# A change to a kernel

A Trainium2 kernel in Tile for eight cores. Each change is traced through the code before it is run; then its result is given, and at the end why.

## The inputs

From the reference program:

~~~python
D_MODEL = 1024
BATCH = 1
SEQ = 256
DEPTH = 2
HEAD_DIM = 64
NSA_HEADS = 8
NSA_KV_GROUPS = 2
NSA_CMP_BLOCK = 32
NSA_CMP_STRIDE = 16
NSA_CMP_HIDDEN = 128
NSA_SEL_BLOCK = 64
NSA_TOP_N = 16
NSA_WINDOW = 512
MOBA_HEADS = 8
MOBA_BLOCK = 256
MOBA_TOP_K = 3
GLA_HEADS = 4
GLA_DK = D_MODEL // (2 * GLA_HEADS)
GLA_DV = D_MODEL // GLA_HEADS
GLA_GATE_RANK = 16
GLA_TAU = 16.0
GLA_CHUNK = 64
Q_BLOCK = 32
LN_EPS = 1e-5
DEEPNORM_ALPHA = (2.0 * DEPTH) ** 0.25
DEEPNORM_BETA = (8.0 * DEPTH) ** -0.25
NEG = -1e30
FORCE_BONUS = 1e4
NSA_W = NSA_HEADS * HEAD_DIM
NSA_KV_W = NSA_KV_GROUPS * HEAD_DIM
MOBA_W = MOBA_HEADS * HEAD_DIM
MIX_W = NSA_W + MOBA_W
EVEN_SPLITS = (NSA_W, 6 * NSA_KV_W, 3 * NSA_HEADS, NSA_W, MOBA_W, MOBA_W, MOBA_W, MOBA_W)
EVEN_IN = sum(EVEN_SPLITS)
ODD_SPLITS = (GLA_HEADS * GLA_DK, GLA_HEADS * GLA_DK, GLA_HEADS * GLA_DV, GLA_GATE_RANK, GLA_HEADS * GLA_DV)
ODD_IN = sum(ODD_SPLITS)
kernel_name = "nsa_moba_gla_deepnorm_hybrid"
def setup_float32(seed: int = 0) -> dict:
    key = jax.random.key(0)
    ks = jax.random.split(key, 16)
    NE = (DEPTH + 1) // 2
    NO = DEPTH // 2
    f32 = jnp.float32
    def nrm(k, shape, scale):
        return jax.random.normal(k, shape, f32) * scale
    L, hd, HID = NSA_CMP_BLOCK, HEAD_DIM, NSA_CMP_HIDDEN
    return {
        "x": jax.random.normal(ks[0], (BATCH, SEQ, D_MODEL), f32),
        "ev_w_in": nrm(ks[1], (NE, D_MODEL, EVEN_IN), D_MODEL ** -0.5),
        "ev_cmp_pos": nrm(ks[2], (NE, 2, L, hd), 0.02),
        "ev_cmp_w1": nrm(ks[3], (NE, 2, L * hd, HID), (L * hd) ** -0.5),
        "ev_cmp_b1": nrm(ks[4], (NE, 2, HID), 0.01),
        "ev_cmp_w2": nrm(ks[5], (NE, 2, HID, hd), HID ** -0.5),
        "ev_w_out": nrm(ks[6], (NE, MIX_W, D_MODEL), DEEPNORM_BETA * MIX_W ** -0.5),
        "ev_ln_g": 1.0 + nrm(ks[7], (NE, D_MODEL), 0.01),
        "ev_ln_b": nrm(ks[8], (NE, D_MODEL), 0.01),
        "od_w_in": nrm(ks[9], (NO, D_MODEL, ODD_IN), D_MODEL ** -0.5),
        "od_gate_w2": nrm(ks[10], (NO, GLA_GATE_RANK, GLA_HEADS * GLA_DK), GLA_GATE_RANK ** -0.5),
        "od_gate_b": nrm(ks[11], (NO, GLA_HEADS * GLA_DK), 0.1),
        "od_gn_g": 1.0 + nrm(ks[12], (NO, GLA_HEADS * GLA_DV), 0.01),
        "od_w_out": nrm(ks[13], (NO, GLA_HEADS * GLA_DV, D_MODEL), DEEPNORM_BETA * (GLA_HEADS * GLA_DV) ** -0.5),
        "od_ln_g": 1.0 + nrm(ks[14], (NO, D_MODEL), 0.01),
        "od_ln_b": nrm(ks[15], (NO, D_MODEL), 0.01),
    }
def setup_float32(seed=0):
    import zlib
    import numpy as np
    out = dict(_drawn_inputs(seed))
    spreads = {}
    factors = {'ev_cmp_pos': 31.076,
     'ev_cmp_b1': 60.023,
     'ev_ln_g': 15.048,
     'ev_ln_b': 33.942,
     'od_gate_w2': 2.695,
     'od_gate_b': 6.244,
     'od_gn_g': 200.0,
     'od_ln_g': 189.898,
     'od_ln_b': 189.284}
    for name, (base, spread) in spreads.items():
        noise = np.random.default_rng([zlib.crc32(name.encode()), seed]).standard_normal(out[name].shape)
        drawn = base * np.exp(spread * noise) if base else spread * noise
        out[name] = __import__('jax').numpy.asarray(drawn.astype(out[name].dtype))
    for name, factor in factors.items():
        out[name] = (out[name] * factor).astype(out[name].dtype)
    return out
def setup_inputs():
    return {k: jnp.asarray(v).astype(jnp.bfloat16) for k, v in setup_float32(0).items()}
~~~

## The kernel

This version passes the check below.

~~~python
import numpy as np
import ml_dtypes
from concourse import mybir
import concourse.bass as bass
BF = mybir.dt.bfloat16
F32 = mybir.dt.float32
ACTF = mybir.ActivationFunctionType
ALU = mybir.AluOpType
AX = mybir.AxisListType
GROUPS = [list(range(8))]
ET = mybir.EngineType
ALPHA = float(4.0 ** 0.25)
AL_HI = float(ml_dtypes.bfloat16(ALPHA))
AL_LO = float(ml_dtypes.bfloat16(ALPHA - AL_HI))
EPS = 1e-5
NEG = -1e30
def input_shard_spec():
    return {}
def _consts():
    bf = ml_dtypes.bfloat16
    p = np.arange(128)
    ident = np.eye(128, dtype=np.float32)
    dm = np.zeros((128, 416), np.float32)
    q, k = p[:, None], p[None, :]
    dm[:, 128:256] = k - (q + 128)
    dm[:, 0:128] = dm[:, 256:384] = np.where(k <= q, k - q, NEG)
    cend = 16 * np.arange(15)[None, :] + 31
    for t in range(2):
        qq = q + 128 * t
        dm[:, 384 + 16 * t:384 + 16 * t + 15] = np.where(cend <= qq, cend - qq, NEG)
    slope = np.stack([ident * 2.0 ** -(c + 1) for c in range(8)])
    cval = np.zeros((128, 2, 15), np.float32)
    for t in range(2):
        cval[:, t] = (cend <= (q + 128 * t))
    s, t = p[:, None], p[None, :]
    T = np.zeros((128, 9, 128), np.float32)
    for li, m in enumerate((64, 32, 16, 8, 4, 2, 1)):
        b0 = (t // (2 * m)) * (2 * m)
        second = (t - b0) >= m
        T[:, li] = np.where(second, (s >= b0 + m) & (s <= t), (s >= t + 1) & (s <= b0 + m - 1))
    T[:, 7] = (s <= t)
    T[:, 8] = (s > t)
    m64 = np.zeros((128, 2, 128), np.float32)
    m64[:, 0] = (s < 64) & (t >= 64)
    m64[:, 1] = ((s // 64) == (t // 64)) & ((s % 64) < 32) & ((t % 64) >= 32)
    md = np.zeros((128, 6, 32), np.float32)
    jl, il = (p % 32)[:, None], np.arange(32)[None, :]
    for li, m in enumerate((16, 8, 4, 2, 1)):
        md[:, li] = ((jl // (2 * m)) == (il // (2 * m))) & ((jl % (2 * m)) < m) & ((il % (2 * m)) >= m)
    md[:, 5] = jl == il
    bmask = ((p // 32)[:, None, None] == np.arange(4)[None, :, None]) * np.ones((1, 1, 32))
    rowm = ((p[:, None] % 32) == (p[None, :] % 32)) / 1024.0
    cb = np.concatenate([ident, dm, cval.reshape(128, -1), np.zeros((128, 2)),
                         m64.reshape(128, -1), md.reshape(128, -1), bmask.reshape(128, -1)], axis=1).astype(bf)
    ct = T.reshape(128, -1).astype(bf)
    eflag = np.stack([np.full((128, 1), float(c % 2), np.float32) for c in range(8)])
    return cb, ct, slope.astype(bf), rowm.astype(np.float32), eflag
def kernel(tc, ins, outs):
    with tc.manual_schedule(engines={ET.PE, ET.Activation, ET.DVE, ET.SP}):
        _body(tc, ins, outs)
def _body(tc, ins, outs):
    nc = tc.nc
    V, S, P, G, SP = nc.vector, nc.scalar, nc.tensor, nc.gpsimd, nc.sync
    cb_np, ct_np, slope_np, rowm_np, eflag_np = _consts()
    cb_d = nc.inline_tensor(cb_np, name="c_cb")
    ct_d = nc.inline_tensor(ct_np, name="c_ct")
    sl_d = nc.inline_tensor(slope_np, name="c_sl")
    rowm_d = nc.inline_tensor(rowm_np, name="c_rowm")
    ef_d = nc.inline_tensor(eflag_np, name="c_ef")
    w0 = ins["ev_w_in"][0].rearrange("(k p) n -> p k n", p=128)
    w1i = ins["od_w_in"][0].rearrange("(k p) n -> p k n", p=128)
    with tc.sbuf_pool(name="sb", bufs=1) as sb, tc.psum_pool(name="ps", bufs=7) as ps, tc.psum_pool(name="psw", bufs=1) as psw:
        def bank(name, dt=F32, parts=128):
            return ps.tile([parts, 512 if dt == F32 else 1024], dt, name=name, tag="bank")
        def T(shape, dt, name):
            return sb.tile(shape, dt, name=name)
        wrm = T([128, 512], BF, "wrm")
        V.memset(wrm[:], 0.0)
        wbank = psw.tile([128, 512], F32, name="wbank")
        def warm(n):
            for _ in range(n):
                P.matmul(wbank[:], lhsT=wrm[:, 0:128], rhs=wrm[:], start=True, stop=True)
        NB = cb_np.shape[1]
        cb = T([128, NB], BF, "cb")
        xs = T([128, 2, 1024], BF, "xs")
        S.dma_start(out=cb[:, 0:128], in_=cb_d[:, 0:128])
        for t in range(2):
            S.dma_start(out=xs[:, t, :], in_=ins["x"][0, 128 * t:128 * t + 128, :])
        S.dma_start(out=cb[:, 128:576], in_=cb_d[:, 128:576])
        pid = SP.partition_id()
        grp = SP.snap(pid // 4)
        ckv = SP.snap((pid % 4) // 2)
        par = SP.snap(pid % 2)
        hd2 = SP.snap(pid // 2)
        S.preload_act_table_set("exp_and_others")
        pid_g = G.partition_id()
        pid_v = V.partition_id()
        par_v = V.snap(pid_v % 2)
        grp_v = V.snap(pid_v // 4)
        par_g = G.snap(pid_g % 2)
        ident = cb[:, 0:128]
        dmask = cb[:, 128:544]
        cval = cb[:, 544:574].rearrange("p (t n) -> p t n", t=2)
        m64 = cb[:, 576:832].rearrange("p (l i) -> p l i", l=2)
        md = cb[:, 832:1024].rearrange("p (l i) -> p l i", l=6)
        bmask = cb[:, 1024:1152].rearrange("p (b i) -> p b i", b=4)
        WA = T([128, 8, 128], BF, "WA")
        WB = T([128, 8, 128], BF, "WB")
        WC = T([128, 8, 128], BF, "WC")
        WV = T([128, 8, 192], BF, "WV")
        WZ = T([128, 8, 128], BF, "WZ")
        W3 = T([128, 8, 3], BF, "W3")
        slI = T([128, 128], BF, "slI")
        cw1 = T([64, 32, 64], BF, "cw1")
        cw2 = T([64, 64], BF, "cw2")
        cpos = T([32, 64], BF, "cpos")
        cb1 = T([64, 1], BF, "cb1")
        def ldw(dst, base, off):
            SP.dma_start(out=dst, in_=w0[:, :, bass.ds(base + off * 64, 64)])
        SP.dma_start(out=WC[:, :, 0:64], in_=w0[:, :, bass.ds(512 + ckv * 128 + grp * 64, 64)])
        ldw(WA[:, :, 0:64], 1816, pid)
        ldw(WA[:, :, 64:128], 0, pid)
        ldw(WB[:, :, 0:64], 2328, pid)
        ldw(WB[:, :, 64:128], 512 + 256, grp)
        SP.dma_start(out=slI[:], in_=sl_d[bass.ds(pid, 1), :, :].rearrange("o p f -> (o p) f"))
        SP.dma_start(out=cpos[:], in_=ins["ev_cmp_pos"][0, bass.ds(ckv, 1), :, :].rearrange("o l d -> (o l) d"))
        SP.dma_start(out=cw1[:], in_=ins["ev_cmp_w1"][0, bass.ds(ckv, 1), :, bass.ds(par * 64, 64)].rearrange("o (l d) h -> d (o l) h", d=64))
        SP.dma_start(out=W3[:], in_=w0[:, :, bass.ds(1280 + pid * 3, 3)])
        ldw(WC[:, :, 64:128], 512 + 512, grp)
        SP.dma_start(out=cb1[:], in_=ins["ev_cmp_b1"][0, bass.ds(ckv, 1), bass.ds(par * 64, 64)].rearrange("o h -> h o"))
        SP.dma_start(out=cw2[:], in_=ins["ev_cmp_w2"][0, bass.ds(ckv, 1), bass.ds(par * 64, 64), :].rearrange("o h d -> (o h) d"))
        ldw(WZ[:, :, 0:64], 1304, pid)
        ldw(WZ[:, :, 64:128], 3352, pid)
        ldw(WV[:, :, 0:64], 2840, pid)
        ldw(WV[:, :, 64:128], 512 + 384, grp)
        cr = T([128, 2, 128], BF, "cr")
        cmine = T([128, 16], BF, "cmine")
        G.memset(cmine[:], 0.0)
        onesr = T([1, 128], BF, "onesr")
        G.memset(onesr[:], 1.0)
        ones_v = T([128, 128], BF, "ones_v")
        G.memset(ones_v[:], 1.0 / 256.0)
        epst = T([128, 1], F32, "epst")
        G.memset(epst[:], EPS)
        for a, val in enumerate((AL_HI, AL_LO)):
            G.tensor_scalar(out=cr[:, a, :], in0=ident, scalar1=val, scalar2=None, op0=ALU.mult)
        wo0 = T([128, 8, 1024], BF, "wo0")
        wo1 = T([128, 8, 1024], BF, "wo1")
        rowm = T([128, 128], F32, "rowm")
        lg = T([128, 2, 2, 256], BF, "lg")
        Wg = T([128, 8, 16], BF, "Wg")
        gw2 = T([16, 128], BF, "gw2")
        gb = T([1, 128], BF, "gb")
        ct = T([128, 9, 128], BF, "ct")
        Wk = T([128, 8, 128], BF, "Wk")
        Wq = T([128, 8, 128], BF, "Wq")
        Wv = T([128, 8, 256], BF, "Wv")
        Wz = T([128, 8, 256], BF, "Wz")
        gnr = T([2, 128], BF, "gnr")
        efl = T([128, 1], F32, "efl")
        def ldlg(L, pre):
            for i, nm in enumerate(("_ln_g", "_ln_b")):
                src = ins[pre + nm][0:1, :].rearrange("o (c n) -> (o c) n", c=4)
                SP.dma_start(out=lg[:, L, i, :], in_=src.unsqueeze(1).to_broadcast([4, 32, 256]))
        def loads_v():
            ldw(WV[:, :, 128:192], 512 + 640, grp)
            SP.dma_start(out=rowm[:], in_=rowm_d[:, :])
            wo0v = ins["ev_w_out"][0].rearrange("(a r p) n -> a p r n", a=2, p=64)
            for q in range(4):
                for a in range(2):
                    SP.dma_start(out=wo0[64 * a:64 * a + 64, 2 * q:2 * q + 2, :], in_=wo0v[a][:, 2 * q:2 * q + 2, :])
            ldlg(0, "ev")
        def loads_2():
            SP.dma_start(out=Wg[:], in_=w1i[:, :, 2048:2064])
            SP.dma_start(out=gw2[:], in_=ins["od_gate_w2"][0, :, bass.ds(hd2 * 128, 128)])
            SP.dma_start(out=gb[:], in_=ins["od_gate_b"][0:1, bass.ds(hd2 * 128, 128)])
            SP.dma_start(out=ct[:], in_=ct_d[:, :].rearrange("p (l t) -> p l t", l=9))
            SP.dma_start(out=gnr[:], in_=ins["od_gn_g"][0:1, bass.ds(hd2 * 256, 256)].rearrange("o (v p) -> (o v) p", p=128))
            SP.dma_start(out=efl[:], in_=ef_d[bass.ds(pid, 1), :, :].rearrange("o p f -> (o p) f"))
            SP.dma_start(out=Wk[:], in_=w1i[:, :, bass.ds(512 + hd2 * 128, 128)])
            SP.dma_start(out=Wq[:], in_=w1i[:, :, bass.ds(hd2 * 128, 128)])
        def loads_3():
            SP.dma_start(out=Wv[:], in_=w1i[:, :, bass.ds(1024 + hd2 * 256, 256)])
            SP.dma_start(out=cb[:, 576:NB], in_=cb_d[:, 576:NB])
            SP.dma_start(out=Wz[:], in_=w1i[:, :, bass.ds(2064 + hd2 * 256, 256)])
            wo1v = ins["od_w_out"][0].rearrange("(k p) n -> p k n", p=128)
            for q in range(4):
                SP.dma_start(out=wo1[:, 2 * q:2 * q + 2, :], in_=wo1v[:, 2 * q:2 * q + 2, :])
            ldlg(1, "od")
        def rsqrt(out, var, tmp, scale=1.0):
            S.activation(out=tmp, in_=var, func=ACTF.Ln, bias=epst[:], scale=scale)
            return S.activation(out=out, in_=tmp, func=ACTF.Exp, scale=-0.5)
        xT = T([128, 8, 256], BF, "xT")
        warm(7)
        for t in range(2):
            for k0_, k1_ in ((0, 5), (5, 8)):
                xp = bank(f"xp{t}{k0_}", BF)
                for k in range(k0_, k1_):
                    P.transpose(xp[:, 128 * (k - k0_):128 * (k - k0_) + 128], xs[:, t, 128 * k:128 * k + 128], ident)
                cp = V.tensor_copy if k0_ == 0 else S.copy
                cp(out=xT[:, k0_:k1_, 128 * t:128 * t + 128], in_=xp[:, 0:128 * (k1_ - k0_)].rearrange("p (k n) -> p k n", n=128))
        xo = T([128, 8, 2, 16], BF, "xo")
        G.tensor_copy(out=xo[:], in_=xT[:].rearrange("p k (e s f) -> p k e s f", e=2, s=8)[:, :, :, bass.ds(pid_g, 1), :].rearrange("p k e s f -> p k e (s f)"))
        KW = T([128, 256], BF, "KW")
        QA = T([128, 256], BF, "QA")
        KA = T([128, 256], BF, "KA")
        CB = T([64, 32, 16], BF, "CB")
        def projT(W, name, lo, hi):
            pt = bank(name)
            for k in range(8):
                P.matmul(pt[lo:hi, 0:256], lhsT=W[:, k, lo:hi], rhs=xT[:, k, :], start=(k == 0), stop=(k == 7))
            return pt
        def qk_bias(br):
            s = bank(f"s{br}")
            P.matmul(s[:, 0:384], lhsT=slI[:], rhs=dmask[:, 0:384], start=True, stop=False)
            return s
        def qk_mm(s, q, kT, r0):
            P.matmul(s[:, 0:128], lhsT=q[r0:r0 + 64, 0:128], rhs=kT[r0:r0 + 64, 0:128], start=False, stop=False)
            P.matmul(s[:, 128:384], lhsT=q[r0:r0 + 64, 128:256], rhs=kT[r0:r0 + 64, :], start=False, stop=True)
        def rowmax(br, s):
            nm = T([128, 2], F32, f"nm{br}")
            V.tensor_reduce(out=nm[:, 0:1], in_=s[:, 0:128], axis=AX.X, op=ALU.max, negate=True)
            V.tensor_reduce(out=nm[:, 1:2], in_=s[:, 128:384], axis=AX.X, op=ALU.max, negate=True)
            return nm
        def exps(br, s, nm):
            pr = T([128, 3, 128], BF, f"pr{br}")
            sm = T([128, 2], F32, f"sm{br}")
            S.activation(out=pr[:, 0, :], in_=s[:, 0:128], func=ACTF.Exp, bias=nm[:, 0:1], accum_out=sm[:, 0:1])
            S.activation(out=pr[:, 1:3, :].rearrange("p a b -> p (a b)"), in_=s[:, 128:384], func=ACTF.Exp, bias=nm[:, 1:2], accum_out=sm[:, 1:2])
            return pr, sm
        def probs(br, s):
            return exps(br, s, rowmax(br, s))
        def scale_p(br, pr, sm, gate):
            rc = T([128, 2], F32, f"rc{br}")
            V.reciprocal(out=rc[:], in_=sm[:])
            for t, sl in ((0, slice(0, 1)), (1, slice(1, 3))):
                V.tensor_scalar(out=pr[:, sl, :], in0=pr[:, sl, :], scalar1=rc[:, t:t + 1], scalar2=gate(t), op0=ALU.mult, op1=ALU.mult)
        def flip(br, pr):
            tp = bank(f"tp{br}", BF)
            for b in range(3):
                P.transpose(tp[:, 128 * b:128 * b + 128], pr[:, b, :], ident)
            return tp
        def flipped(br, tp, copy):
            pT = T([128, 3, 128], BF, f"pT{br}")
            copy(out=pT[:].rearrange("p a b -> p (a b)"), in_=tp[:, 0:384])
            return pT
        pc = projT(WC, "pc", 0, 64)
        cin = pc[0:64, 0:256]
        cwin = bass.AP(tensor=cin.tensor, offset=cin.offset, ap=[list(cin.ap[0]), [1, 32], [16, 15]])
        V.tensor_copy(out=CB[:, :, 0:15], in_=cwin)
        pA = projT(WA, "pA", 0, 128)
        V.tensor_scalar(out=QA[:], in0=pA[:, 0:256], scalar1=0.125, scalar2=None, op0=ALU.mult)
        warm(1)
        s_m = qk_bias("m")
        s_s = qk_bias("s")
        pB = projT(WB, "pB", 0, 128)
        pp = bank("pp", BF)
        P.transpose(pp[0:64, 0:32], cpos[:], ident[0:32, 0:32])
        S.copy(out=KA[:], in_=pB[:, 0:256])
        V.tensor_copy(out=CB[:, :, 15:16], in_=pp[0:64, 0:32].rearrange("p (l o) -> p l o", o=1))
        warm(1)
        qk_mm(s_m, QA, KA, 0)
        qk_mm(s_s, QA, KA, 64)
        hp = bank("hp")
        for l in range(32):
            P.matmul(hp[0:64, 0:16], lhsT=cw1[:, l, :], rhs=CB[:, l, :], start=(l == 0), stop=(l == 31))
        prm, smm = probs("m", s_m)
        nms = rowmax("s", s_s)
        hb = T([64, 2], F32, "hb")
        V.tensor_tensor(out=hb[:, 0:1], in0=hp[0:64, 15:16], in1=cb1[:], op=ALU.add)
        V.tensor_scalar(out=hb[:, 1:2], in0=hb[:, 0:1], scalar1=0.5, scalar2=None, op0=ALU.mult)
        he = T([64, 15], F32, "he")
        S.activation(out=he[:], in_=hp[0:64, 0:15], func=ACTF.Tanh, bias=hb[:, 1:2], scale=0.5)
        ht = T([64, 15], F32, "ht")
        V.tensor_scalar(out=ht[:], in0=hp[0:64, 0:15], scalar1=hb[:, 0:1], scalar2=0.5, op0=ALU.add, op1=ALU.mult)
        V.memset(WV[0:1, 0, 128:129], 0.0)
        loads_v()
        g3 = bank("g3")
        g3v = g3[:, 0:6].rearrange("p (t n) -> p t n", t=2)
        for t in range(2):
            for k in range(8):
                P.matmul(g3v[:, t, :], lhsT=xT[:, k, 128 * t:128 * t + 128], rhs=W3[:, k, :], start=(k == 0), stop=(k == 7))
        pw = projT(WC, "pw", 64, 128)
        gq = T([128, 2, 3], F32, "gq")
        S.activation(out=gq[:], in_=g3v, func=ACTF.Tanh, scale=0.5)
        prs, sms = exps("s", s_s, nms)
        hh = T([64, 15], BF, "hh")
        V.scalar_tensor_tensor(out=hh[:], in0=he[:], scalar=1.0, in1=ht[:], op0=ALU.add, op1=ALU.mult)
        s_w = qk_bias("w")
        kp = bank("kp")
        P.matmul(kp[64:128, 0:15], lhsT=cw2[:], rhs=hh[:], start=True, stop=True)
        scale_p("m", prm, smm, lambda t: 0.5)
        V.tensor_copy(out=cmine[64:128, 0:15], in_=kp[64:128, 0:15])
        call = T([128, 8, 16], BF, "call")
        with tc.collective(replica_groups=GROUPS, shared_outs=[call[:]], sems=1) as cc:
            (recv,) = cc.sems
            inc = cc.remote_dma_broadcast_einops(call[:], cmine[:], remote_sem=recv, repeat="R p f -> S p R f")
            cc.wait_inc(recv, inc, acquire=[call[:]])
        V.tensor_copy(out=KW[64:128, :], in_=pw[64:128, 0:256])
        V.tensor_scalar(out=gq[:], in0=gq[:], scalar1=1.0, scalar2=0.25, op0=ALU.add, op1=ALU.mult)
        cvg = T([128, 2, 15], F32, "cvg")
        for t in range(2):
            G.tensor_scalar(out=cvg[:, t, :], in0=cval[:, t, :], scalar1=gq[:, t, 0:1], scalar2=None, op0=ALU.mult)
        tpm = flip("m", prm)
        pTm = flipped("m", tpm, S.copy)
        qk_mm(s_w, QA, KW, 64)
        scale_p("s", prs, sms, lambda t: gq[:, t, 1:2])
        zt = projT(WZ, "zt", 0, 128)
        tps = flip("s", prs)
        pTs = flipped("s", tps, S.copy)
        nmw = rowmax("w", s_w)
        prw, smw = exps("w", s_w, nmw)
        th = T([128, 256], F32, "th")
        S.activation(out=th[:], in_=zt[:, 0:256], func=ACTF.Tanh, scale=0.5)
        kcv = T([128, 4, 16], BF, "kcv")
        V.tensor_copy(out=kcv[64:128, :, :], in_=call[64:128, bass.ds(grp_v * 4, 4), :])
        VT = T([128, 2, 192], BF, "VT")
        ob = bank("ob")
        def vproj(b):
            pv = bank(f"pv{b}")
            pvv = pv[:, 0:128].rearrange("p (t n) -> p t n", t=2)
            for t in range(2):
                for k in range(8):
                    P.matmul(pvv[:, t, :], lhsT=xT[:, k, 128 * t:128 * t + 128], rhs=WV[:, k, 64 * b:64 * b + 64], start=(k == 0), stop=(k == 7))
            S.copy(out=VT[:, :, 64 * b:64 * b + 64], in_=pvv)
        def pv_mm(b, pT, o, first, last):
            P.matmul(o[:, 0:256], lhsT=VT[:, 0, 64 * b:64 * b + 64], rhs=pT[:, 0:2, :].rearrange("p a b -> p (a b)"), start=first, stop=False)
            P.matmul(o[:, 128:256], lhsT=VT[:, 1, 64 * b:64 * b + 64], rhs=pT[:, 2, :], start=False, stop=last)
        vproj(0)
        vproj(1)
        cs = bank("cs")
        csv = cs[:, 0:32].rearrange("p (t n) -> p t n", t=2)
        for t in range(2):
            P.matmul(csv[:, t, 0:15], lhsT=slI[:], rhs=dmask[:, 384 + 16 * t:384 + 16 * t + 15], start=True, stop=False)
            for u in range(2):
                P.matmul(csv[:, t, 0:15], lhsT=QA[64:128, 128 * t:128 * t + 128], rhs=kcv[64:128, u, 0:15], start=False, stop=(u == 1))
        vcp = bank("vcp")
        for u in range(2):
            P.matmul(vcp[0:15, 0:64], lhsT=kcv[64:128, 2 + u, 0:15], rhs=ident[64:128, 64:128], start=(u == 0), stop=(u == 1))
        pv_mm(0, pTm, ob[64:128], True, True)
        pv_mm(1, pTs, ob[0:64], True, False)
        nmc = T([128, 2], F32, "nmc")
        V.tensor_reduce(out=nmc[:], in_=csv[:, :, 0:15], axis=AX.X, op=ALU.max, negate=True)
        prc = T([128, 2, 15], BF, "prc")
        smc = T([128, 2], F32, "smc")
        for t in range(2):
            S.activation(out=prc[:, t, :], in_=csv[:, t, 0:15], func=ACTF.Exp, bias=nmc[:, t:t + 1], accum_out=smc[:, t:t + 1])
        scale_p("w", prw, smw, lambda t: gq[:, t, 2:3])
        tpw = flip("w", prw)
        vc = T([15, 64], BF, "vc")
        S.copy(out=vc[:], in_=vcp[0:15, 0:64])
        vproj(2)
        S.preload_act_table_set("natural_log_exp_and_others")
        rcc = T([128, 2], F32, "rcc")
        V.reciprocal(out=rcc[:], in_=smc[:])
        for t in range(2):
            V.scalar_tensor_tensor(out=prc[:, t, :], in0=prc[:, t, :], scalar=rcc[:, t:t + 1], in1=cvg[:, t, :], op0=ALU.mult, op1=ALU.mult)
        pTw = flipped("w", tpw, V.tensor_copy)
        pct = bank("pct", BF)
        for t in range(2):
            P.transpose(pct[0:15, 128 * t:128 * t + 128], prc[:, t, :], ident)
        pcT = T([15, 256], BF, "pcT")
        V.tensor_copy(out=pcT[:], in_=pct[0:15, 0:256])
        zs = T([128, 256], F32, "zs")
        V.scalar_tensor_tensor(out=zs[:], in0=th[:], scalar=1.0, in1=zt[:, 0:256], op0=ALU.add, op1=ALU.mult)
        pv_mm(2, pTw, ob[0:64], False, False)
        P.matmul(ob[0:64, 0:256], lhsT=vc[:], rhs=pcT[:], start=False, stop=True)
        ogT = T([128, 256], BF, "ogT")
        V.tensor_tensor(out=ogT[:], in0=ob[:, 0:256], in1=zs[:], op=ALU.mult)
        V.memset(Wg[0:1, 0, 0:1], 0.0)
        loads_2()
        oR = T([128, 8, 2, 16], BF, "oR")
        with tc.collective(replica_groups=GROUPS, shared_outs=[oR[:]], sems=1) as cc:
            (recv,) = cc.sems
            inc = cc.remote_dma_broadcast_einops(oR[:], ogT[:].rearrange("p (e g) -> p e g", e=2), remote_sem=recv, rearrange="R p e (S f) -> S p R e f")
            cc.wait_inc(recv, inc, acquire=[oR[:]])
        def residual(y, lhs):
            for a in range(2):
                for hb2 in range(2):
                    for cg in range(4):
                        P.matmul(y[hb2][32 * cg:32 * cg + 32, 0:128], lhsT=lhs(2 * cg + hb2), rhs=cr[:, a, :], start=(a == 0), stop=False, tile_position=(0, 32 * cg))
        def out_proj(y, lhs, wo, gap):
            for kt in range(8):
                if gap and kt % 2 == 0:
                    warm(gap)
                for hb2 in range(2):
                    for cg in range(4):
                        P.matmul(y[hb2][32 * cg:32 * cg + 32, 0:128], lhsT=lhs(kt), rhs=wo[:, kt, 256 * cg + 128 * hb2:256 * cg + 128 * hb2 + 128], start=False, stop=(kt == 7), tile_position=(0, 32 * cg))
        def layer_norm(y, L, out, fill):
            st = T([128, 4], F32, f"st{L}")
            junk = T([128, 2, 128], BF, f"junk{L}")
            V.tensor_reduce(out=st[:, 0:1], in_=y[0][:, 0:128], axis=AX.X, op=ALU.add)
            S.activation(out=junk[:, 1, :], in_=y[1][:, 0:128], func=ACTF.Square, accum_out=st[:, 3:4])
            V.tensor_reduce(out=st[:, 2:3], in_=y[1][:, 0:128], axis=AX.X, op=ALU.add)
            S.activation(out=junk[:, 0, :], in_=y[0][:, 0:128], func=ACTF.Square, accum_out=st[:, 1:2])
            fs = bank(f"fs{L}")
            P.matmul(fs[:, 0:2], lhsT=rowm[:], rhs=st[:, 0:2], start=True, stop=False)
            P.matmul(fs[:, 0:2], lhsT=rowm[:], rhs=st[:, 2:4], start=False, stop=True)
            if fill:
                fill()
            ms = T([128, 4], F32, f"ms{L}")
            V.tensor_copy(out=ms[:, 0:2], in_=fs[:, 0:2])
            V.scalar_tensor_tensor(out=ms[:, 2:3], in0=ms[:, 0:1], scalar=ms[:, 0:1], in1=ms[:, 1:2], op0=ALU.mult, op1=ALU.subtract)
            rsqrt(ms[:, 3:4], ms[:, 2:3], ms[:, 2:3], scale=-1.0)
            fo = [bank(f"fo{L}{h}") for h in range(2)]
            for h in range(2):
                V.scalar_tensor_tensor(out=fo[h][:, 0:128], in0=y[h][:, 0:128], scalar=ms[:, 0:1], in1=lg[:, L, 0, 128 * h:128 * h + 128], op0=ALU.subtract, op1=ALU.mult)
            for h in range(2):
                V.scalar_tensor_tensor(out=out[:, 128 * h:128 * h + 128], in0=fo[h][:, 0:128], scalar=ms[:, 3:4], in1=lg[:, L, 1, 128 * h:128 * h + 128], op0=ALU.mult, op1=ALU.add)
        y0 = [bank("y0a"), bank("y0b")]
        residual(y0, lambda kt: xo[:, kt, :, :].rearrange("p e f -> p (e f)"))
        warm(4)
        out_proj(y0, lambda kt: oR[:, kt, :, :].rearrange("p e f -> p (e f)"), wo0, 0)
        warm(2)
        xr = T([128, 256], BF, "xr")
        wgp = bank("wgp", BF)
        gnp = bank("gnp", BF)
        def fill():
            for k in range(8):
                P.transpose(wgp[0:16, 128 * k:128 * k + 128], Wg[:, k, :], ident)
            P.transpose(gnp[:, 0:2], gnr[:], ident[0:2, 0:2])
            warm(1)
        layer_norm(y0, 0, xr[:], fill)
        x1m = T([128, 2, 4, 32], BF, "x1m")
        WgT = T([16, 1024], BF, "WgT")
        S.copy(out=WgT[:], in_=wgp[0:16, :])
        for hb2 in range(2):
            xtp = bank(f"xtp{hb2}", BF)
            P.transpose(xtp[:, 0:128], xr[:, 128 * hb2:128 * hb2 + 128], ident)
            V.tensor_copy(out=x1m[:, hb2, :, :].rearrange("p c r -> p (c r)"), in_=xtp[:, 0:128])
        V.memset(Wv[0:1, 0, 0:1], 0.0)
        loads_3()
        x1 = [T([128, 8, 8, 16], BF, f"x1_{h}") for h in range(2)]
        with tc.collective(replica_groups=GROUPS, shared_outs=[x1[0][:], x1[1][:]], sems=2) as cc:
            incs = []
            for h in range(2):
                incs.append(cc.remote_dma_broadcast_einops(x1[h][:], x1m[:, h, :, :].rearrange("p c (e f) -> p (c e) f", e=2), remote_sem=cc.sems[h], repeat="R p k f -> S p k R f"))
            for h in range(2):
                cc.wait_inc(cc.sems[h], incs[h], acquire=[x1[h][:]])
        gn = T([128, 2], F32, "gn")
        V.tensor_copy(out=gn[:], in_=gnp[:, 0:2])
        We = T([128, 8, 128], BF, "We")
        for hf in range(2):
            wep = bank(f"wep{hf}")
            for k in range(4):
                P.matmul(wep[:, 128 * k:128 * k + 128], lhsT=WgT[:, 128 * (4 * hf + k):128 * (4 * hf + k) + 128], rhs=gw2[:], start=True, stop=True)
            if hf == 0:
                S.copy(out=We[:, 0:4, :].rearrange("p a b -> p (a b)"), in_=wep[:])
            else:
                V.tensor_copy(out=We[:, 4:8, :].rearrange("p a b -> p (a b)"), in_=wep[:])
        warm(5)
        x1o = T([128, 2, 4, 128], BF, "x1o")
        for h in range(2):
            V.tensor_copy(out=x1o[:, h], in_=x1[h][:].rearrange("p (c e) s f -> p c e (s f)", e=2)[:, :, bass.ds(par_v, 1), :].rearrange("p c e n -> p c (e n)"))
        KT = [(h, c) for h in range(2) for c in range(4)]
        def t0(h, c):
            return x1[h][:, 2 * c, :, :].rearrange("p s f -> p (s f)")
        def to(h, c):
            return x1o[:, h, c, :]
        la = T([128, 2, 128], BF, "la")
        def gate_mm(t, tok):
            up = bank(f"up{t}")
            P.matmul(up[:, 0:128], lhsT=onesr[:], rhs=gb[:], start=True, stop=False)
            for i, (h, c) in enumerate(KT):
                P.matmul(up[:, 0:128], lhsT=tok(h, c), rhs=We[:, 2 * c + h, :], start=False, stop=(i == 7))
            return up
        def gate_act(t, up):
            ua = T([128, 128], F32, f"ua{t}")
            S.activation(out=ua[:], in_=up[:, 0:128], func=ACTF.Abs)
            S.activation(out=ua[:], in_=ua[:], func=ACTF.Exp, scale=-1.0)
            S.activation(out=ua[:], in_=ua[:], func=ACTF.Ln, bias=1.0)
            V.scalar_tensor_tensor(out=la[:, t, :], in0=up[:, 0:128], scalar=0.0, in1=ua[:], op0=ALU.min, op1=ALU.subtract)
        QK = T([128, 2, 128], BF, "QK")
        k0 = T([128, 128], BF, "k0")
        def dproj(W, tok, name):
            pt = bank(name)
            for i, (h, c) in enumerate(KT):
                P.matmul(pt[:, 0:128], lhsT=W[:, 2 * c + h, :], rhs=tok(h, c), start=(i == 0), stop=(i == 7))
            return pt
        up1 = gate_mm(1, to)
        ko = dproj(Wk, to, "ko")
        V.tensor_copy(out=QK[:, 0, :], in_=ko[:, 0:128])
        gate_act(1, up1)
        qo = dproj(Wq, to, "qo")
        V.tensor_scalar(out=QK[:, 1, :], in0=qo[:, 0:128], scalar1=float(128.0 ** -0.5), scalar2=None, op0=ALU.mult)
        E = T([128, 9, 128], BF, "E")
        X = T([128, 7, 128], BF, "X")
        Ef = E[:].rearrange("p l t -> p (l t)")
        ctf = ct[:].rearrange("p l t -> p (l t)")
        def decay(c0, c1, t):
            dp = bank(f"dp{c0}")
            P.matmul(dp[:, 0:c1 - c0], lhsT=la[:, t, :], rhs=ctf[:, c0:c1], start=True, stop=True)
            S.activation(out=Ef[:, c0:c1], in_=dp[:, 0:c1 - c0], func=ACTF.Exp, scale=1.0 / 16.0)
        def xmul(li, m):
            qk0 = QK[:]
            comp = bass.AP(tensor=qk0.tensor, offset=qk0.offset, ap=[list(qk0.ap[0]), [2 * m, 64 // m], [128 + m, 2], [1, m]])
            V.tensor_tensor(out=X[:, li, :].rearrange("p (b h j) -> p b h j", h=2, j=m), in0=E[:, li, :].rearrange("p (b h j) -> p b h j", h=2, j=m), in1=comp, op=ALU.mult)
        kt0 = dproj(Wk, t0, "kt0")
        V.tensor_scalar(out=k0[:], in0=kt0[:, 0:128], scalar1=efl[:], scalar2=None, op0=ALU.mult)
        decay(512, 1024, 1)
        decay(0, 512, 1)
        up0 = gate_mm(0, t0)
        Xq = T([128, 128], BF, "Xq")
        Xk = T([128, 128], BF, "Xk")
        vv = T([128, 2, 256], BF, "vv")
        def vproj1(t, tok):
            vp1 = bank(f"vp1{t}")
            for i, (h, c) in enumerate(KT):
                P.matmul(vp1[:, 0:256], lhsT=tok(h, c), rhs=Wv[:, 2 * c + h, :], start=(i == 0), stop=(i == 7))
            S.copy(out=vv[:, t, :], in_=vp1[:, 0:256])
        for li, m in ((4, 4), (5, 2), (6, 1), (3, 8), (2, 16), (1, 32), (0, 64)):
            xmul(li, m)
        gate_act(0, up0)
        vproj1(1, to)
        gp = bank("gp")
        gpv = gp[:, 0:192].rearrange("p (l i) -> p l i", l=6)
        for li in (5, 2, 3, 4, 1, 0):
            for b in range(4):
                sl = slice(32 * b, 32 * b + 32)
                if li < 5:
                    P.matmul(gpv[sl, li, :], lhsT=X[:, 2 + li, sl], rhs=X[:, 2 + li, sl], start=True, stop=True, tile_position=(0, 32 * b))
                else:
                    P.matmul(gpv[sl, li, :], lhsT=QK[:, 0, sl], rhs=QK[:, 1, sl], start=True, stop=True, tile_position=(0, 32 * b))
        ap64 = bank("ap64")
        for li in range(2):
            P.matmul(ap64[:, 128 * li:128 * li + 128], lhsT=X[:, li, :], rhs=X[:, li, :], start=True, stop=True)
        AT = T([128, 4, 128], BF, "AT")
        gm = T([128, 6, 32], F32, "gm")
        V.tensor_tensor(out=gm[:], in0=gpv, in1=md, op=ALU.mult)
        gr = T([128, 32], BF, "gr")
        with nc.allow_low_precision(reason="attention weights rounded to bf16 for the value matmul"):
            V.tensor_reduce(out=gr[:], in_=gm[:].rearrange("p l i -> p i l"), axis=AX.X, op=ALU.add)
        V.tensor_tensor(out=AT[:, 2, :].rearrange("p (b i) -> p b i", b=4), in0=gr[:].unsqueeze(1).to_broadcast([128, 4, 32]), in1=bmask, op=ALU.mult)
        V.tensor_tensor(out=AT[:, 0:2, :], in0=ap64[:, 0:256].rearrange("p (l i) -> p l i", l=2), in1=m64, op=ALU.mult)
        decay(1024, 1152, 0)
        zp1 = bank("zp1")
        zv = zp1[:, 0:256].rearrange("p (v n) -> p v n", v=2)
        for v in range(2):
            for i, (h, c) in enumerate(KT):
                P.matmul(zv[:, v, :], lhsT=Wz[:, 2 * c + h, 128 * v:128 * v + 128], rhs=to(h, c), start=(i == 0), stop=(i == 7))
        ze = T([128, 2, 128], F32, "ze")
        S.activation(out=ze[:], in_=zv, func=ACTF.Abs)
        S.activation(out=ze[:], in_=ze[:], func=ACTF.Exp, scale=-1.0)
        S.activation(out=ze[:], in_=ze[:], func=ACTF.Ln, bias=1.0)
        V.tensor_tensor(out=Xq[:], in0=E[:, 7, :], in1=QK[:, 1, :], op=ALU.mult)
        V.tensor_tensor(out=Xk[:], in0=E[:, 8, :], in1=k0[:], op=ALU.mult)
        vproj1(0, t0)
        xp1 = bank("xp1")
        P.matmul(xp1[:, 0:128], lhsT=Xk[:], rhs=Xq[:], start=True, stop=True)
        V.tensor_copy(out=AT[:, 3, :], in_=xp1[:, 0:128])
        V.scalar_tensor_tensor(out=ze[:], in0=zv, scalar=0.0, in1=ze[:], op0=ALU.min, op1=ALU.subtract)
        S.activation(out=ze[:], in_=ze[:], func=ACTF.Exp)
        zg = T([128, 2, 128], F32, "zg")
        opn = bank("opn")
        ov = opn[:, 0:256].rearrange("p (v n) -> p v n", v=2)
        for v in range(2):
            for i, l in enumerate((0, 1, 2, 3)):
                P.matmul(ov[:, v, :], lhsT=vv[:, 0 if l == 3 else 1, 128 * v:128 * v + 128], rhs=AT[:, l, :], start=(i == 0), stop=(i == 3))
        sq = T([128, 2, 128], BF, "sq")
        S.activation(out=sq[:], in_=ov, func=ACTF.Square)
        for v in range(2):
            V.scalar_tensor_tensor(out=zg[:, v, :], in0=zv[:, v, :], scalar=gn[:, v:v + 1], in1=ze[:, v, :], op0=ALU.mult, op1=ALU.mult)
        ow = T([128, 2, 128], F32, "ow")
        V.tensor_tensor(out=ow[:], in0=ov, in1=zg[:], op=ALU.mult)
        msp = bank("msp")
        for v in range(2):
            P.matmul(msp[:, 0:128], lhsT=ones_v[:], rhs=sq[:, v, :], start=(v == 0), stop=(v == 1))
        rsp = bank("rsp")
        rsl = T([128, 128], F32, "rsl")
        rsqrt(rsp[:, 0:128], msp[:, 0:128], rsl[:])
        of = T([128, 2, 128], BF, "of")
        V.tensor_tensor(out=of[:], in0=ow[:], in1=rsp[:, 0:128].unsqueeze(1).to_broadcast([128, 2, 128]), op=ALU.mult)
        oR1 = T([128, 2, 8, 16], BF, "oR1")
        with tc.collective(replica_groups=GROUPS, shared_outs=[oR1[:]], sems=1) as cc:
            (recv,) = cc.sems
            inc = cc.remote_dma_broadcast_einops(oR1[:], of[:], remote_sem=recv, rearrange="R p v (S f) -> S p v R f")
            cc.wait_inc(recv, inc, acquire=[oR1[:]])
        yf = [bank("yfa"), bank("yfb")]
        residual(yf, lambda kt: x1m[:, kt % 2, kt // 2, :])
        warm(5)
        out_proj(yf, lambda kt: oR1[:, kt % 2, 2 * (kt // 2):2 * (kt // 2) + 2, :].rearrange("p a f -> p (a f)"), wo1, 0)
        fin = T([128, 256], BF, "fin")
        layer_norm(yf, 1, fin[:], None)
        full = T([128, 8, 256], BF, "full")
        with tc.collective(replica_groups=GROUPS, shared_outs=[full[:]], sems=1) as cc:
            (recv,) = cc.sems
            inc = cc.remote_dma_broadcast_einops(full[:], fin[:], remote_sem=recv, repeat="R (g f) c -> S (R f) g c", sizes={"f": 16})
            cc.wait_inc(recv, inc, acquire=[full[:]])
        for e in range(2):
            eng = SP if e == 0 else S
            eng.dma_start(out=outs[0][0, 128 * e:128 * e + 128, :].rearrange("p (g c) -> p g c", g=4), in_=full[:].rearrange("p (g e) c -> p g e c", e=2)[:, :, e, :])
~~~

## The check

Each version is built for the chip and then run in the instruction-level simulator with its race detector on. The run must end, and the outputs must be finite and agree with the reference within bounds. A version can fail by a data race, a semaphore race, a deadlock, NaN or inf, wrong values, a read of memory that it has not written, or a refusal by the build. The simulator fills memory that was never written with NaN and refuses most reads of bytes that still belong to an earlier tile. Tile gives a tile its slot at its first write; tiles of one tag take their slots in the order in which the code first writes them, while other ready work may be reordered; a deadlock over slots is found when the kernel is built.

## Change 1, to the kernel above

~~~diff
--- before.py
+++ after.py
@@ -2,6 +2,7 @@
 import ml_dtypes
 from concourse import mybir
 import concourse.bass as bass
+from concourse.libnrt import CoreAddress, get_dma_mask_from_physical, logical_to_physical_core_id
 BF = mybir.dt.bfloat16
 F32 = mybir.dt.float32
 ACTF = mybir.ActivationFunctionType
@@ -584,8 +585,29 @@
         full = T([128, 8, 256], BF, "full")
         with tc.collective(replica_groups=GROUPS, shared_outs=[full[:]], sems=1) as cc:
             (recv,) = cc.sems
-            inc = cc.remote_dma_broadcast_einops(full[:], fin[:], remote_sem=recv, repeat="R (g f) c -> S (R f) g c", sizes={"f": 16})
-            cc.wait_inc(recv, inc, acquire=[full[:]])
+            for arm in tc.SwitchCoreId([ET.Pool], n=128):
+                base = arm.logical - arm.logical % 8
+                r = arm.logical % 8
+                dst = logical_to_physical_core_id(base, arm.node_id_4)
+                to = CoreAddress.from_physical(dst)
+                mask = get_dma_mask_from_physical(arm.pa.phys, dst)
+                lanes = [b for b in range(16) if mask >> b & 1]
+                each = len(lanes) // 8
+                cc.remote_dma_fused([
+                    bass.RemoteDMATransfer(
+                        dma_engine_mask=sum(1 << b for b in lanes[each * g:each * g + each]),
+                        srcs=[fin[16 * g:16 * g + 16, :]],
+                        dsts=[bass.Dst(full[16 * r:16 * r + 16, g, :], rid=to.rid, pnc=to.pnc, write_sem=recv.sem)],
+                        alu_op=bass.HOSTGEN_ALU_COPY,
+                    )
+                    for g in range(8)
+                ])
+                if r == 0:
+                    total = 0
+                    for q in range(8):
+                        src = logical_to_physical_core_id(base + q, arm.node_id_4)
+                        total += bin(get_dma_mask_from_physical(src, dst)).count("1")
+                    cc.wait_inc(recv, total, acquire=[full[:]])
         for e in range(2):
             eng = SP if e == 0 else S
             eng.dma_start(out=outs[0][0, 128 * e:128 * e + 128, :].rearrange("p (g c) -> p g c", g=4), in_=full[:].rearrange("p (g e) c -> p g e c", e=2)[:, :, e, :])
~~~

### Trace

1. The diff in order.
 - The import adds `CoreAddress`, `get_dma_mask_from_physical` and `logical_to_physical_core_id`. It touches no memory.
 - The broadcast of `fin` into `full` on all eight cores and the unconditional `cc.wait_inc(recv, inc, acquire=[full[:]])` are removed.
 - A `tc.SwitchCoreId([ET.Pool], n=128)` is added. Each arm sends eight `[16, 256]` bf16 blocks of `fin` to one core, `dst`, each raising `recv.sem` there.
 - A wait for `total` on `recv`, with the acquire of `full`, is added under `if r == 0`.
 - The closing output DMAs on SP and ACT are unchanged. They still read all of `full`.

2. Placement of the data. The removed pattern was `"R (g f) c -> S (R f) g c"` with f = 16, so sender R, row 16g+f, landed at partition 16R+f, slot g, on every S. The new pair is `srcs=[fin[16 * g:16 * g + 16, :]]` and `dsts=[bass.Dst(full[16 * r:16 * r + 16, g, :]...`.
 - For r = 0, g = 0, rows 0–15 go to partitions 0–15, slot 0.
 - For r = 3, g = 5, rows 80–95 go to partitions 48–63, slot 5.
 - For r = 7, g = 7, rows 112–127 go to partitions 112–127, slot 7.
 Source and destination shapes are both [16, 256] bf16. The 64 blocks over eight senders cover 128 partitions × 8 slots once each, with no overlap. On the receiving core the layout is the one the output DMA expects.

3. Legality of the operands. `fin` and `full` are SBUF tiles, so DMA can reach them. Partitions are taken through dim 0 only (16 rows), and the last dim is 256 contiguous elements, 512 B. A bf16-to-bf16 copy involves no cast. `full` is the same tile of 4 KiB per partition as before, so space does not change.

4. Which core is the destination? `base = arm.logical - arm.logical % 8` and `dst = logical_to_physical_core_id(base, arm.node_id_4)`. For logical 0 to 7, `base` is 0; for logical 13 it is 8. So `dst` is the first core of each group of eight, and every arm sends only there. No printed line sends to logical 1 to 7 of the group. The old repeat over S did.

5. Semaphore count on the receiver. `lanes` are the set bits of the mask between sender and `dst`, and `each = len(lanes) // 8`.
 - With 16 lanes, `each` is 2: g = 0 takes lanes 0–1, g = 3 lanes 6–7, g = 7 lanes 14–15. All bits are used, 16 increments per sender at one per engine. The waiter's `total` then counts 16 for each such sender, and 16 arrive from it.
 - With 8 lanes, `each` is 1, and both sides give 8 per sender.
 - With a count above 8 and not divisible by 8, the sender uses fewer lanes than `total` counts, and core 0 would hang.
 The mask function's body is left out, so the lane count is not known. The sums agree for 8 or 16. The loop over q calls the same function with the same `dst`, with `src` standing for each sender, so the two sides agree wherever the count is a multiple of 8.

6. Can an early count satisfy the wait? The Trainium skill says each participating engine's last descriptor raises the semaphore after that engine's data, and only the full count means that everything has landed. The wait is for the whole sum over all eight senders, on a semaphore taken for this collective alone, so on the first core no partial set of arrivals meets it.

7. Does `fin` exist before it is sent? `layer_norm(yf, 1, fin[:], None)` writes both halves, `out[:, 128 * h:128 * h + 128]` for h = 0 and 1, before the collective in program order. The fused transfer names `fin` as its source, so the dependency is visible to Tile. The new sends sit on Pool, as the switch's engine list says. Pool reads no PSUM here.

8. What did the removed wait order, and where? `cc.wait_inc(recv, inc, acquire=[full[:]])` ran on all eight cores and stood between the arrival of `full` and the output DMAs. Its replacement stands under `if r == 0`.
 - r = 0: Pool waits for `total`, `full` is acquired, and the output DMAs follow.
 - r = 4: Pool issues eight sends, skips the `if`, and leaves the arm without a wait.
 - r = 7: the same.
 Since nothing arrives on r = 1 to 7, a missing wait there cannot race with an arriving write. The question is instead what those cores read.

9. Who writes `full` on r = 1 to 7? The lines naming it are its allocation, `shared_outs=[full[:]]`, the remote destination, the acquire, and the closing read. There is no memset and no local copy. The remote destination is `full` at address `to`, which is the first core even when the sender is core 5. So on seven cores no instruction writes any of its 128 × 8 × 256 elements.

10. Do those cores read it? `for e in range(2):` is outside the switch and carries no core condition. SP at e = 0 reads `full[:].rearrange(...)[:, :, 0, :]`, and ACT at e = 1 reads `[:, :, 1, :]`. Both run on every core and together read the whole tile. For r = 3 all 128 partitions of slots 0, 2, 4 and 6 go to output rows 0–127, and slots 1, 3, 5 and 7 to rows 128–255.

11. Could the bytes be finite leftovers? `sb` is opened with `bufs=1`, and `full` is the only tile under that name, so it shares no slot with an earlier tile. Its bytes are never-written memory, which the simulator holds as NaN. The read of unwritten memory comes first, and the copy of NaN into those cores' `outs[0]` follows from it.

12. Does it matter if only the first core's output is compared? The lines that choose which cores' outputs are compared are left out. The check as worded lists a read of unwritten memory as a failure in itself, and seven cores make one on every schedule. If neither the read nor the other outputs are examined on those cores, the first core's data is right by steps 2, 5 and 6.

13. Weighing. On the receiving core, placement, shapes and counts close for 8 or 16 lanes; an odd lane count above 8 would be a hang but rests on an unseen function. The fault certain from the printed lines is on the other seven cores: `full` lost its only writer there while the unconditional output DMAs kept reading it. The forecast is a read of never-written memory, with NaN in those cores' outputs as its consequence. The main doubt is whether cores other than the first are examined.

Verdict before the run: it reads memory that it has not written, or goes out of bounds (chance of passing: 36 in 100).

### Result

The version read memory that it had not written, or went out of bounds.

~~~text
concourse.bass_interp.WorkerFailure: Worker process crashed during simulation: 4 (exit code 1), 5 (exit code 1), 7 (exit code 1)
Worker 4 raised RuntimeError: Attempt to read data for sbuf tensor full_1004 (id: 114) accessed memory that's uninitialized
(The other workers' errors are in this exception's `raised`, and on stderr.)
~~~

## Why change 1 failed

Another version passed the same check. Against the failing version:

~~~diff
--- before.py
+++ after.py
@@ -145,6 +145,8 @@
         G.memset(epst[:], EPS)
         for a, val in enumerate((AL_HI, AL_LO)):
             G.tensor_scalar(out=cr[:, a, :], in0=ident, scalar1=val, scalar2=None, op0=ALU.mult)
+        full = T([128, 8, 256], BF, "full")
+        G.memset(full[:], 0.0)
         wo0 = T([128, 8, 1024], BF, "wo0")
         wo1 = T([128, 8, 1024], BF, "wo1")
         rowm = T([128, 128], F32, "rowm")
@@ -582,7 +584,6 @@
         out_proj(yf, lambda kt: oR1[:, kt % 2, 2 * (kt // 2):2 * (kt // 2) + 2, :].rearrange("p a f -> p (a f)"), wo1, 0)
         fin = T([128, 256], BF, "fin")
         layer_norm(yf, 1, fin[:], None)
-        full = T([128, 8, 256], BF, "full")
         with tc.collective(replica_groups=GROUPS, shared_outs=[full[:]], sems=1) as cc:
             (recv,) = cc.sems
             for arm in tc.SwitchCoreId([ET.Pool], n=128):
~~~

The message reports a read of `full` on worker 4, where nothing had written it. The code gives the cause. Every arm sets `base = arm.logical - arm.logical % 8` and derives `dst` from it, so all eight senders push into one core, logical 0 of the group. The other seven receive nothing. The removed `repeat="R (g f) c -> S (R f) g c"` pushed to every receiver S, which protected the same output lines in the passing kernel.

The closing loop `for e in range(2):` stands outside the switch, so SP and ACT read all of `full` on every core. `full` has no other writer. Workers 4, 5 and 7 are the crashes listed, all with `r` nonzero; only worker 4's error text is printed, and the message does not say which of the two DMAs (SP or ACT) read first.

The repair moves the allocation up and adds `G.memset(full[:], 0.0)`, so every byte is written before the read. It gives the seven cores zeros, not the result: it silences the read. That this version passed implies those cores' outputs are not held to the reference.

On a chip (not run) the code shows those cores copying leftover SBUF bytes into their own `outs[0]`; the first core's data is untouched, so likely only the checker objects.

The trace in hindsight. Steps 4, 9 and 10 decided it: one destination, no local writer, an unconditional read on every core. Step 8 is false at "Pool waits for `total`": `cc.wait_inc` by default executes nothing and holds no engine; later accesses of `full` wait for the count. Its "leaves the arm without a wait" misses that the join pads the other arms up to the largest total, so no count is missing there. Neither changes the cause. Steps 11 and 13 foresee NaN copied to outputs; the run stopped at the read. Step 12's doubt is settled: cores other than the first are examined for such reads. Step 5's lane count rests on an unseen function. Its possible hang for a count not divisible by 8 stands unchanged in the passing version, which ran through.

To carry over. When a push to every core is replaced by sends to one core, list for each other core who still writes the destination buffer, and check whether later reads of it run on all cores.
